# A change to a kernel

A Trainium2 kernel in raw Bass. Each change is traced through the code before it is run; then its result is given, and at the end why.

## The inputs

From the reference program:

~~~python
D_MODEL = 1024
BATCH = 1
SEQ = 256
DEPTH = 1
HEAD_DIM = 64
RMS_EPS = 1e-6
NEG_INF = -1e30
ATTN_SCALE = HEAD_DIM ** -0.5
POOL_WIDTH = 512
POOL_GROUPS = 4
POOL_GROUP_DIM = POOL_WIDTH // POOL_GROUPS
POOL_WINDOWS = (2, 4, 8, 16)
SWA_Q_HEADS = 8
SWA_KV_HEADS = 2
SWA_GROUP = SWA_Q_HEADS // SWA_KV_HEADS
SWA_WINDOW = 128
SWA_BLOCK = 128
SWA_WIDTH = SWA_Q_HEADS * HEAD_DIM
SWA_KV_WIDTH = SWA_KV_HEADS * HEAD_DIM
MOBA_HEADS = 8
MOBA_BLOCK = 256
MOBA_TOPK = 3
MOBA_Q_CHUNK = 64
MOBA_WIDTH = MOBA_HEADS * HEAD_DIM
N_BRANCH = 3
IN_SIZES = (POOL_WIDTH, POOL_WIDTH,
            SWA_WIDTH, SWA_KV_WIDTH, SWA_KV_WIDTH, SWA_WIDTH,
            MOBA_WIDTH, MOBA_WIDTH, MOBA_WIDTH, MOBA_WIDTH,
            N_BRANCH * D_MODEL)
IN_WIDTH = sum(IN_SIZES)
N_FOX_HEADS = 8
N_SB_HEADS = 8
FOX_WIDTH = N_FOX_HEADS * HEAD_DIM
SB_WIDTH = N_SB_HEADS * HEAD_DIM
N_GROUPS = 4
EXPERTS_PER_GROUP = 4
N_EXPERTS = N_GROUPS * EXPERTS_PER_GROUP
TOP_K_EXPERTS = 2
N_MOD = 6
def setup_inputs(seed=0):
    out = dict(first_inputs(seed))
    for name, value in second_inputs(seed + 1).items():
        if name != "x":
            out[name + "_2"] = value
    return out
def setup_inputs(seed=0):
    import zlib
    import numpy as np
    out = dict(_drawn_inputs(seed))
    spreads = {}
    factors = {'sink_logits': 8.0,
     'ada_b_2': 3.33,
     'norm1_g_2': 8.0,
     'b_forget_2': 8.0,
     'norm2_g_2': 5.529,
     'router_group_b_2': 8.0,
     'router_expert_b_2': 8.0,
     'final_g_2': 2.802}
    for name, (base, spread) in spreads.items():
        noise = np.random.default_rng([zlib.crc32(name.encode()), seed]).standard_normal(out[name].shape)
        drawn = base * np.exp(spread * noise) if base else spread * noise
        out[name] = jnp.asarray(drawn.astype(out[name].dtype))
    for name, factor in factors.items():
        out[name] = (out[name] * factor).astype(out[name].dtype)
    return out
~~~

## The kernel

This version passes the check below. Parts that the changes do not touch are left out, as marked.

~~~python
from contextlib import ExitStack
import numpy as np
import concourse.bass as bass
from concourse import mybir
F32 = mybir.dt.float32
F32R = mybir.dt.float32r
I32 = mybir.dt.int32
ALU = mybir.AluOpType
ACT = mybir.ActivationFunctionType
X = mybir.AxisListType.X
LN_EXP, SILU_SET = "natural_log_exp_and_others", "silu_and_others"
P = 128
T = 256
TT = T // P
D = 1024
KD = D // P
HD = 64
W512 = 512
# ... lines 19 to 25 left out
SLOTS = 64
# ... lines 27 to 31 left out
SPLIT = 4
POOL_FROM = 1
FIRST = ("cv",)
PIECES = (1, 0, 2, 3)
ADA_EARLY = 8
IN1 = dict(ax=0, az=512, bq=1024, bkv=1536, bz=1792, cq=2304, ck=2816, cv=3328, cz=3840, gate=4352)
IN2 = dict(qa=0, ka=512, va=1024, fa=1536, qb=1544, kb=2056, vb=2568, gate=3080)
VEC = {}
# ... lines 40 to 42 left out
    VEC[_name] = slice(_at, _at + _n)
    _at += _n
N_VEC = _at
CON = {}
# ... lines 47 to 69 left out
def plan():
    steps = []
    unit = lambda *u: steps.append(("unit",) + u)
    def unit_and_heads(u, n):
        if n == 2:
            steps.append(("begin",) + u)
            heads(todo)
        unit(*u)
# ... lines 78 to 87 stand in the diff
        if ada_due:
            unit("mod", ada_due.pop(0))
        if ada and not mod_only:
# ... lines 91 to 106 left out
    for name in ("cz", "bz", "az", "ax", "cq", "ck"):
        unit("fm", name, 0)
        unit("fm", name, 1)
        if name in ("ax", "ck"):
            some_ada()
# ... lines 112 to 119 stand in the diff
    for n, (u, entering) in enumerate(seq):
        unit_and_heads(u, entering)
# ... lines 122 to 131 stand in the diff
            some_ada()
    assert not todo
    steps += [("sigmoid", 16), ("y_split", "b"), ("fa_split",), ("y_split_low", "b")]
# ... lines 135 to 173 left out
            some_ada()
    some_ada(mod_only=True)
    unit("fa",)
# ... lines 177 to 184 stand in the diff
           (("proj", "f", 0, 1), 1), (("proj", "f", 1, 0), 0), (("proj", "f", 1, 1), 0)]
    for u, n in seq:
        unit_and_heads(u, n)
# ... lines 188 to 218 left out
    split = []
    for s in steps:
        split += [c for c in chunk_of(s) if c[0] != "ada" and c not in split]
    places, before = [], {}
# ... lines 223 to 231 left out
    for m, (place, first_use) in enumerate(places):
        if split[m] == FIRST:
            continue
        for i, q in enumerate(PIECES):
            at = min([place + i * (first_use - place) // (2 * SPLIT)] + [p for p, _ in places[m + 1:m + 2]])
# ... lines 237 to 240 left out
    steps = [x for i, s in enumerate(steps) for x in before.get(i, []) + [s]]
# ... lines 242 to 277 left out
def last_reader(chunk, first=False):
# ... lines 279 to 288 left out
    return slots, loads, uses, sorted((at, s) for s, at in enumerate(free))
SLOTS_OF_CHUNKS, LOADS_OF_SLOT, DENSE_LOADS, SLOTS_LEFT = place_chunks()
# ... lines 291 to 302 left out
def two_block_kernel(nc, a, out):
# ... lines 304 to 308 left out
    with ExitStack() as ctx:
        def sb(name, shape, dt=F32):
            return ctx.enter_context(nc.sbuf_tensor(name, shape, dt))
        def sem(name):
            return ctx.enter_context(nc.semaphore(name))
        rounded = {}
        def two_names(name, shape):
            at = -(-nc.sbuf_base // 32) * 32
            t = sb(name, shape)
# ... lines 318 to 332 stand in the diff
        probT = attn[:, 2:4, :]
        stat = sb("stat", [P, 10, 9])
        hstat = sb("hstat", [P, 2, 12])
        mod = sb("mod", [P, 2 * N_MOD, 4])
        aff = sb("aff", [P, 2, KD])
        c_wide = sb("c_wide", [P, KD, 32])
# ... lines 339 to 345 stand in the diff
        xn = gate_tm[:, 0]
# ... lines 347 to 352 stand in the diff
        fm4 = lambda at: work[:, at:at + 1024].rearrange("p (n t) -> p n t", n=4)
        y_high = dict(c=fm4(0), b=fm4(1024), a=fm4(2048), f=fm4(0), s=fm4(1024))
        y_low = {br: mixed[:, i] for br, i in dict(c=0, b=1, a=2, f=0, s=1).items()}
# ... lines 356 to 359 left out
        qm, km, vm, qs = fm4(0), fm4(1024), tm2(2048), fm4(3072)
        kb2, vb2 = gates[:, 16:20, :], gates[:, 20:24, :].rearrange("p k t -> p (k t)").rearrange("p (t n) -> p t n", t=TT)
        kvs = work[:, 4096:4608]
        soft = mixed[:, 2, 0:3, :].rearrange("p k t -> p (k t)").rearrange("p (b n) -> p b n", b=2)
# ... lines 364 to 376 left out
        unit_bank, o_bank, score_bank, trans_bank = bank[0:3], bank[3], bank[4:6], bank[6:8]
        out_bank = bank[0:4]
        gu_bank, x_bank = bank[4:6], bank[6:8]
        cs = lambda name: con[:, CON[name]]
        ident, ones = cs("ident"), cs("ones")
        x_loaded = [sem(f"x_loaded{t}") for t in range(TT)]
        ident_loaded = sem("ident_loaded")
        con_loaded = sem("con_loaded")
# ... lines 385 to 416 left out
        scores_done = sem("scores_done")
        scores_masked = sem("scores_masked")
        max_ready = sem("max_ready")
        exp_done = sem("exp_done")
        probs_ready = sem("probs_ready")
        pt_done = sem("pt_done")
        stick_ready = sem("stick_ready")
        pt_evicted = sem("pt_evicted")
        o_done = sem("o_done")
        o_evicted = sem("o_evicted")
# ... lines 427 to 432 stand in the diff
        sel_ready = sem("sel_ready")
        rounds_ready = sem("rounds_ready")
        dve_chain = sem("dve_chain")
# ... lines 436 to 460 left out
        def evicted(u):
            return (act_evicted if evictor(u) == "act" else dve_evicted), evict_count(u)
# ... lines 463 to 505 left out
        def _(sp):
# ... lines 507 to 516 left out
            first = slot(FIRST).rearrange("p (k n) -> p k n", n=W512)
            for q in pieces(FIRST):
                rows = slice(q * KD // SPLIT, (q + 1) * KD // SPLIT)
                sp.dma_start(first[:, rows, :], chunk_source(FIRST)[:, rows, :]).then_inc(first_loaded[q], 16)
            for n, c in enumerate(CHUNKS):
# ... lines 522 to 525 left out
                at, last_use = SLOTS_OF_CHUNKS[n]
# ... lines 527 to 604 left out
        def _(pe):
# ... lines 606 to 621 left out
            def unit(n, u, halves):
# ... lines 623 to 690 left out
                elif kind == "proj":
                    _, br, t, half = u
# ... lines 693 to 698 left out
                elif kind == "mT":
                    _, blk, t, half = u
                    pe.wait_ge(*evicted(("proj", "a" if blk == 1 else "s", t, half)))
# ... lines 702 to 704 left out
                elif kind == "wout":
                    _, blk, t, half = u
                    w = parts(("wout", blk, half), W512)
                    pe.wait_ge(*evicted(("mT", blk, t, 1)))
# ... lines 709 to 712 left out
                elif kind == "FT":
                    pe.wait_ge(fox_ready, 1)
# ... lines 715 to 717 left out
                elif kind == "logit":
                    t = u[1]
                    for k in range(KD):
                        if k % 4 == 0:
                            pe.wait_ge(*evicted(("hT", 2, t, k // 4)))
# ... lines 723 to 735 left out
            def operands(h):
                if h < 8:
# ... lines 738 to 800 stand in the diff
                                        skip_group_check=True)
            rank_bank = (len(UNITS) - 1) % 3
            EARLY_RESIDUALS = [i for i in range(4) if i != rank_bank][-2:]
            n, begun = 0, False
            for s in STEPS:
                if s == ("unit", "rank"):
                    pe.wait_ge(o_evicted, 16)
                    pe.wait_ge(act_evicted, evict_count([u for u in UNITS if evictor(u) == "act"][-1]))
                    pe.wait_ge(*evicted(("logit", 1)))
# ... lines 810 to 911 left out
        def _(act_e):
            links = [0]
            def link(ins):
                links[0] += 1
                ins.then_inc(act_chain, 1)
                act_e.wait_ge(act_chain, links[0])
# ... lines 918 to 1005 left out
            def probs(h):
                s = score[:, h % 2, :]
                if h < 24:
                    st = hstat[:, h % 2, :]
                    act_e.wait_ge(max_ready, h + 1)
                    if 8 <= h < 16:
                        nc.scalar.activation(st[:, 4:6], st[:, 0:2], ACT.Exp, bias=vec[:, VEC["sink"]][:, h - 8:h - 7])
                    nc.scalar.activation(s[:, 0:P], s[:, 0:P], ACT.Exp, bias=st[:, 0:1], accum_out=st[:, 2:3])
                    nc.scalar.activation(s[:, P:384], s[:, P:384], ACT.Exp, bias=st[:, 1:2], accum_out=st[:, 3:4])\
                      .then_inc(exp_done, 1)
                else:
                    z = soft[:, h % 2, :]
                    act_e.wait_ge(scores_masked, h + 1)
                    if h >= 26:
                        act_e.wait_ge(pt_done, h - 1)
                    else:
                        act_e.wait_ge(unit_done, UNITS.index(("proj", "a", 1, 1)) + 1)
                    link(nc.scalar.activation(z, s, ACT.Abs))
                    link(nc.scalar.activation(z, z, ACT.Exp, scale=-1.0))
                    nc.scalar.activation(z, z, ACT.Ln, bias=1.0).then_inc(exp_done, 1)
# ... lines 1026 to 1032 stand in the diff
                else:
                    act_e.wait_ge(stick_ready, h - 23)
                    nc.scalar.activation(probT[:, h % 2, :], score[:, h % 2, :], ACT.Exp).then_inc(pt_evicted, 1)
            def sigmoid(first_tile):
                block = 2 if first_tile < 16 and gates_made[0] >= 3 else 1
                units = [u for u in UNITS if u[0] == "tm" and u[1] in [f"{'gh'[block - 1]}{first_tile // 4 + i}" for i in range(2)]]
# ... lines 1039 to 1045 left out
            def split(c, q):
# ... lines 1047 to 1054 left out
                nc.scalar.activation(as_rounded(high(c)[:, piece]), src[:, piece], ACT.Copy).then_inc(chunk_hi, 1)
            def y_split(br):
                if br == "a":
                    act_e.wait_ge(*evicted(("mix", 1)))
                act_e.wait_ge(o_evicted, dict(a=4, c=4, b=8, f=12, s=16)[br])
                nc.scalar.activation(as_rounded(y_high[br]), y_low[br], ACT.Copy).then_inc(y_hi, 1)
            def load_final_g(i):
                if i == 0:
# ... lines 1063 to 1069 stand in the diff
                act_e.wait_ge(small_loaded, 16 * 3)
                nc.scalar.activation(as_rounded(fa_hi[:, :, :]), fa_w[:, :, :], ACT.Copy).then_inc(fa_hi_ready, 1)
            def logf():
# ... lines 1073 to 1075 left out
                nc.scalar.activation(fox[:, 1, :], fox[:, 2, :], ACT.Ln, bias=1.0).then_inc(fox_log, 1)
            n = 0
            for s in STEPS:
                if s[0] == "unit":
                    unit(n, s[1:])
                    n += 1
                elif s[0] == "norm":
# ... lines 1083 to 1092 stand in the diff
                    act_e.wait_ge(group_shifted, 1)
                    nc.scalar.activation(rt[:, 100:140], rt[:, 100:140], ACT.Exp).then_inc(group_exp, 1)
            def xg_half(it):
# ... lines 1096 to 1105 left out
            with act_e.Fori(0, rounds) as r:
                with act_e.Fori(0, PAIRS) as pair:
                    it = r * PAIRS + pair
                    for e in range(2):
                        act_e.wait_ge(gu_done, it * 2 + e + 1)
                        nc.scalar.activation(sil[HD:P, e, :], gu_bank[e][0:HD, :], ACT.Silu).then_inc(silu_done, 1)
# ... lines 1112 to 1116 left out
                    for half in range(2):
# ... lines 1118 to 1123 left out
                        nc.scalar.activation(as_rounded(y_high_pair[:, cols]), y_pair[:, cols], ACT.Copy).then_inc(y_high_ready, 1)
# ... lines 1125 to 1127 left out
        def _(pool_e):
            for s in STEPS:
                if s[0] == "split" and not low_on_dve(*s[1:]):
                    _, c, q = s
# ... lines 1132 to 1136 left out
        def _(dve):
            v = nc.vector
            links = [0]
            def link(ins):
                links[0] += 1
                ins.then_inc(dve_chain, 1)
                dve.wait_ge(dve_chain, links[0])
            dve.wait_ge(c_exp, 1)
            link(v.tensor_scalar(c_tmp[:, 1, :], c_tmp[:, 0, :], 1.0, None, ALU.add))
            link(v.reciprocal(c_tmp[:, 0, :], c_tmp[:, 1, :]))
# ... lines 1147 to 1153 stand in the diff
                dve.wait_ge(half_sumsq_ready, HALF_NORMS.index((n, t)) + 1)
                v.tensor_scalar(s[:, 8:9], s[:, 6:7], 1.0 / D, EPS, ALU.mult, ALU.add).then_inc(half_mean_ready, 1)
            def norm(n, t):
# ... lines 1157 to 1163 left out
                v.tensor_scalar(s[:, 1:2], s[:, 0:1], 1.0 / D, eps, ALU.mult, ALU.add).then_inc(ms_ready, 1)
# ... lines 1165 to 1178 left out
                else:
# ... lines 1180 to 1186 left out
                    v.tensor_scalar(xn[:, t, :], x_res[:, t, :], rstd, None, ALU.mult).then_inc(xn_ready, 1)
            def unit(n, u):
# ... lines 1189 to 1202 left out
                if kind == "hT" and u[1] == 0:
                    _, _, t, half = u
                    rows, cols = slice(4 * half, 4 * half + 4), slice(t * P, (t + 1) * P)
                    last = v.tensor_tensor(as_rounded(hT_lo[:, rows, cols]), b.rearrange("p (k t) -> p k t", k=4),
                                           was_rounded(hT[:, rows, cols]), ALU.subtract)
                elif kind == "hT":
                    _, norm_i, t, half = u
# ... lines 1210 to 1220 left out
                    if norm_i == 1:
                        link(last)
                        rows = slice(4 * half, 4 * half + 4), slice(t * P, (t + 1) * P)
                        last = v.tensor_tensor(as_rounded(hT_lo[:, rows[0], rows[1]]), hT_lo[:, rows[0], rows[1]],
                                               was_rounded(hT[:, rows[0], rows[1]]), ALU.subtract)
                elif kind == "mT":
                    _, blk, t, half = u
# ... lines 1228 to 1242 left out
                elif kind == "mod":
                    c = u[1]
                    if c // 2 in (2, 5):
                        dve.wait_ge(gate_rows_loaded, 16)
                        row = gate_rows[:, c // 2 == 5, (c % 2) * W512:(c % 2 + 1) * W512]
# ... lines 1248 to 1251 left out
                elif kind == "proj":
                    _, br, t, half = u
                    place = dict(c=2, b=1, a=0, f=0, s=1)
                    at = lambda br: gate_tm[:, place[br], t, half * W512:(half + 1) * W512]
# ... lines 1256 to 1261 left out
                elif kind == "wout":
                    _, blk, t, half = u
# ... lines 1264 to 1266 left out
                    else:
                        dve.wait_ge(dve_evicted, evict_count(u) - 1)
                        link(v.tensor_tensor(tmp, b[:, :], gate_rows[:, 0, half * W512:(half + 1) * W512], ALU.mult))
                        last = v.tensor_tensor(x, x, tmp, ALU.add)
                elif kind == "logit":
# ... lines 1272 to 1278 stand in the diff
                    pos = rt[:, 300:336].rearrange("p (t e) -> p t e", t=TT)
                    sel = rt[:, 0:32].rearrange("p (t e) -> p t e", t=TT)
                    link(v.scalar_tensor_tensor(pos[:, :, 0:16], b[:, 0:32].rearrange("p (t e) -> p t e", t=TT), 1.0,
# ... lines 1282 to 1286 left out
            def pool():
                dve.wait_ge(*evicted(("fm", "ax", 1)))
# ... lines 1289 to 1302 left out
            def split_low(c, q):
# ... lines 1304 to 1307 left out
            def y_split_low(br):
                dve.wait_ge(y_hi, Y_SPLITS.index(br) + 1)
                v.tensor_tensor(as_rounded(y_low[br]), y_low[br], was_rounded(y_high[br]), ALU.subtract).then_inc(y_split_done, 1)
            def fa_split():
                dve.wait_ge(fa_hi_ready, 1)
                v.tensor_tensor(as_rounded(fa_w[:, :, :]), fa_w[:, :, :], was_rounded(fa_hi[:, :, :]), ALU.subtract).then_inc(fa_split_done, 1)
            def mods(i):
                c = (2, 8)[i]
                dve.wait_ge(*evicted(("mod", c + 1)))
# ... lines 1317 to 1329 stand in the diff
                    else:
                        dve.wait_ge(pt_evicted, h - 1)
                mask = cs("mask_causal" if h < 8 or 16 <= h < 24 else "mask_swa" if h < 16 else "mask_strict")
                if 16 <= h < 24:
                    v.scalar_tensor_tensor(s[:, 0:P], b[:, 0:P], foxT[:, 0, h - 16:h - 15], mask[:, 0:P], ALU.add, ALU.add)
                    v.scalar_tensor_tensor(s[:, P:384], b[:, P:384], foxT[:, 1, h - 16:h - 15], mask[:, P:384], ALU.add, ALU.add)\
# ... lines 1336 to 1374 stand in the diff
            def logf():
                dve.wait_ge(fox_log, 1)
# ... lines 1377 to 1382 stand in the diff
                more = rt[:, scratch:scratch + 16 * n].rearrange("p (n i j) -> p n i j", n=n, i=4)
                same = rt[:, scratch + 16 * n:scratch + 32 * n].rearrange("p (n i j) -> p n i j", n=n, i=4)
                tie = cs("tie").rearrange("p (i j) -> p i j", i=4).unsqueeze(1).to_broadcast([P, n, 4, 4])
                v.tensor_tensor(more, other, own, ALU.is_gt)
                link(v.tensor_tensor(same, other, own, ALU.is_equal))
                link(v.tensor_tensor(same, same, tie, ALU.mult))
# ... lines 1389 to 1395 stand in the diff
            def route():
                dve.wait_ge(*evicted(("logit", 1)))
                fours = TT + TT * 4
# ... lines 1399 to 1413 left out
                v.tensor_tensor(sel, two, top.unsqueeze(2).to_broadcast([P, 8, 4]), ALU.mult).then_inc(sel_ready, 1)
# ... lines 1415 to 1430 left out
            def slots():
                dve.wait_ge(*evicted(("rank",)))
# ... lines 1433 to 1438 left out
                v.tensor_scalar(n_rounds[:, :], r[:, 3:4], 1.0, None, ALU.add).then_inc(rounds_ready, 1)
# ... lines 1440 to 1442 left out
            def columns(ap, pair):
                return ap[:, :, bass.ds(pair * 2, 2)].unsqueeze(3).to_broadcast([P, TT, 2, SLOTS])
            n = 0
            for s in STEPS:
# ... lines 1447 to 1454 stand in the diff
                for k in range(4, KD):
                    last = v.tensor_scalar(xg[:, k, :], x_bank[1][:, (k - 4) * P:(k - 3) * P], aff[:, 1, k:k + 1],
                                           mod[:, 7, k - 4:k - 3], ALU.mult, ALU.add)
# ... lines 1458 to 1460 left out
            def combined(it, pair, first=False):
# ... lines 1462 to 1464 left out
                v.tensor_tensor(combine, onehot, columns(comb, pair), ALU.mult).then_inc(combine_ready, 1)
            def slots_turned(it, odd):
                dve.wait_ge(combT_done, it + 1)
                turned = x_bank[0][:, 0:T]
                for e in range(2):
                    v.tensor_reduce(weight[HD:P, e:e + 1], turned[e * SLOTS:(e + 1) * SLOTS, :], X, ALU.add)
                v.tensor_scalar(as_rounded(slotT[odd]), turned, 0.0, None, ALU.not_equal).then_inc(slotT_ready, 1)
# ... lines 1472 to 1477 left out
            v.tensor_copy(as_rounded(y_high_pair), y_pair).then_inc(y_high_ready, 2)
            dve.wait_ge(y_high_ready, 2)
            v.tensor_tensor(as_rounded(y_pair), y_pair, was_rounded(y_high_pair), ALU.subtract).then_inc(y_ready, 2)
            def expert_pair(it, pair, odd):
                dve.wait_ge(gather_done, it * 2 + 2)
                dve.wait_ge(combine_ready, it + 1)
                v.tensor_tensor(onehot, iota, columns(pos, pair + 1), ALU.is_equal).then_inc(onehot_ready, 1)
                combined(it + 1, pair + 1)
                for e in range(2):
                    dve.wait_ge(silu_done, it * 2 + e + 1)
                    v.scalar_tensor_tensor(act[e * SLOTS:(e + 1) * SLOTS, :], sil[HD:P, e, :], weight[HD:P, e:e + 1],
                                           gu_bank[e][HD:P, :], ALU.mult, ALU.mult).then_inc(act_ready, 1)
# ... lines 1490 to 1492 left out
                for e in range(2):
                    dve.wait_ge(down_done, it * 2 + e + 1)
                    rows = slice(e * SLOTS, (e + 1) * SLOTS)
# ... lines 1496 to 1505 left out
            with dve.Fori(0, rounds) as r:
# ... lines 1507 to 1510 left out
                v.tensor_scalar(pos, pos, -float(SLOTS), None, ALU.add).then_inc(pos_moved, 1)
                dve.wait_ge(pos_moved, r + 1)
            for t in range(TT):
                norm(4, t)
def by_partition(w):
    return np.ascontiguousarray(w.reshape(-1, P, w.shape[1]).transpose(1, 0, 2).reshape(P, -1))
# ... lines 1517 to 1530 stand in the diff
    else:
        w, at = ((inp["w_in"], IN1["gate"]) if c[0][0] == "g" else (inp["w_in_2"], IN2["gate"]))
        at += W512 * int(c[0][1])
    return w[0][:, at:at + W512]
def kernel(**inputs):
    import concourse.bacc as bacc
    from concourse.bass_utils import run_bass_kernel_spmd
    inp = {k: np.asarray(v) for k, v in inputs.items()}
    columns = lambda v: v.reshape(-1, P).T
    rows = lambda v: np.broadcast_to(v.reshape(1, -1), (P, v.size))
    forget = np.zeros((P, 1), np.float32)
    forget[0:8, 0] = inp["b_forget_2"][0]
# ... lines 1543 to 1549 stand in the diff
    arrays["chunks"] = np.stack([by_partition(chunk_weights(inp, c)) for c in WIDE_CHUNKS])
    arrays["w_bkv"] = by_partition(chunk_weights(inp, ("bkv",)))
    for n in ("expert_w_gate_2", "expert_w_up_2", "expert_w_down_2"):
# ... lines 1553 to 1567 left out
~~~

## The check

Each version is built for the chip and then run in the instruction-level simulator with its race detector on. The run must end, and the outputs must be finite and agree with the reference within bounds. A version can fail by a data race, a semaphore race, a deadlock, NaN or inf, wrong values, a read of memory that it has not written, or a refusal by the build. The simulator fills memory that was never written with NaN and refuses most reads of bytes that still belong to an earlier tile.

## Change 1, to the kernel above

~~~diff
--- before.py
+++ after.py
@@ -78,10 +78,14 @@
         heads(todo, min(n, 1))
     def heads(todo, n=1):
         for _ in range(n):
-            h = todo.pop(0)
-            for kind, g in (("S", h), ("T", h - 1), ("V", h - 2)):
-                if first <= g < last:
-                    steps.append((kind, g))
+            steps.extend(todo.pop(0))
+    def pairs_of_heads(first):
+        turns = [[("S", first), ("P", first)], []]
+        for p in range(first, first + 8):
+            more = p + 1 < first + 8
+            turns.append([("S", p + 1)] * more + [("T", p)] + [("P", p + 1)] * more)
+            turns.append([("V", p)])
+        return turns
     ada = list(range(2 * N_MOD))
     ada_due = []
     def some_ada(mod_only=False):
@@ -112,8 +116,7 @@
         if name == "ax":
             steps.append(("pool",))
     steps.append(("load_final_g", 0))
-    first, last = 0, 16
-    todo = list(range(0, 18))
+    todo = pairs_of_heads(0)
     seq = [(("fm", "bq", 0), 1), (("fm", "bq", 1), 1), (("bkv",), 1), (("mix", 0), 0), (("mix", 1), 0)]
     seq += [(("tm", f"g{i}", t), 2 if (i, t) in ((2, 0), (3, 0), (0, 0)) else 1) for i in (4, 5, 2, 3, 0, 1) for t in range(TT)]
     low_due = None
@@ -122,10 +125,10 @@
         if low_due:
             steps.append(("y_split_low", low_due))
             low_due = None
-        if n == 10:
+        if n == 11:
             steps.append(("y_split", "c"))
             low_due = "c"
-        if n == 11:
+        if n == 12:
             steps.append(("y_split", "a"))
             low_due = "a"
         if u in (("bkv",), ("tm", "g5", 1), ("tm", "g3", 1)):
@@ -177,8 +180,7 @@
     steps.append(("logf",))
     unit("fm", "qb", 0)
     unit("FT",)
-    first, last = 16, 32
-    todo = list(range(16, 34))
+    todo = pairs_of_heads(8)
     seq = [(("fm", "qb", 1), 1), (("fm", "kb", 0), 1), (("fm", "kb", 1), 2), (("tm", "h0", 0), 1),
            (("tm", "h0", 1), 2), (("tm", "h1", 0), 1), (("tm", "h1", 1), 2), (("tm", "h2", 0), 1),
            (("tm", "h2", 1), 2), (("tm", "h3", 0), 1), (("tm", "h3", 1), 2), (("proj", "f", 0, 0), 1),
@@ -318,15 +320,15 @@
             rounded[name] = nc.alloc_sbuf_tensor_at(name + "_rounded", shape, F32R, offset=at)
             return t
         shared = dict(hT=[P, KD, T], work=[P, 6656], mixed=[P, 3, 4, T],
-                      gates=[P, 24, T], fa_w=[P, KD, 8], fa_hi=[P, KD, 8], x_res=[P, TT, D])
+                      gates=[P, 24, T], fa_w=[P, KD, 8], fa_hi=[P, KD, 8], x_res=[P, TT, D],
+                      sig=[P, 2, W512], fox_pick=[40, 8])
         ring = [two_names(f"ring{i}", [P, CHUNK]) for i in range(RING + 2)]
-        hT, work, mixed, gates, fa_w, fa_hi, x_res = (two_names(n, shape) for n, shape in shared.items())
+        hT, work, mixed, gates, fa_w, fa_hi, x_res, sig, fox_pick = (two_names(n, shape) for n, shape in shared.items())
         as_rounded = lambda ap: bass.AP(rounded[ap.tensor.name], ap.offset, ap.ap)
         was_rounded = lambda ap: as_rounded(ap).bitcast(F32)
         con = sb("con", [P, N_CON])
         vec = sb("vec", [P, N_VEC])
         gate_rows = sb("gate_rows", [P, 2, D])
-        sig = sb("sig", [P, 2, W512])
         ada_acc = sb("ada_acc", [P, W512])
         attn = sb("attn", [P, 4, 384])
         score = attn[:, 0:2, :]
@@ -339,7 +341,6 @@
         c_tmp = sb("c_tmp", [P, 2, KD])
         pw = sb("pw", [P, 4, P])
         rt_w = sb("rt_w", [P, KD, 20])
-        fox_neg_ident = sb("fox_neg_ident", [8, 8])
         foxT = sb("foxT", [P, TT, 8])
         n_rounds = sb("n_rounds", [P, 1], I32)
         gate_tm = gates[:, :, :].rearrange("p k t -> p (k t)").rearrange("p (b t f) -> p b t f", b=3, t=TT)
@@ -347,6 +348,7 @@
         fin_g = sig[:, :, :].rearrange("p h n -> p (h n)")
         norm_rows = fin_g
         fox = sig[0:8, :, :].rearrange("p h n -> p (h n)").rearrange("p (r t) -> p r t", r=4)
+        fox_split = sig[0:40, 0, 0:384]
         tmp = attn[:, :, :].rearrange("p b n -> p (b n)")[:, D:D + W512]
         junk = attn[:, :, :].rearrange("p b n -> p (b n)")[:, 0:D]
         hT_lo = work[:, 4608:6656].rearrange("p (k t) -> p k t", k=KD)
@@ -427,6 +429,7 @@
         fox_abs = sem("fox_abs")
         fox_log = sem("fox_log")
         fox_ready = sem("fox_ready")
+        fox_split_done = sem("fox_split_done")
         mods_ready = sem("mods_ready")
         group_shifted = sem("group_shifted")
         group_exp = sem("group_exp")
@@ -738,63 +741,71 @@
                     lo = HD * (h % 2)
                     return qm[lo:lo + HD, h // 2], km[lo:lo + HD, h // 2], [vm[:, t, h * HD:(h + 1) * HD] for t in range(TT)]
                 if h < 16:
-                    g = (h - 8) // 4
-                    lo = HD * g
-                    return (qs[lo:lo + HD, (h - 8) % 4], kvs[lo:lo + HD, 0:T],
-                            [kvs[:, T + t * P + g * HD:T + t * P + (g + 1) * HD] for t in range(TT)])
+                    lo = HD * (h % 2)
+                    return (qs[lo:lo + HD, (h - 8) // 2], kvs[lo:lo + HD, 0:T],
+                            [kvs[:, T + t * P + lo:T + t * P + lo + HD] for t in range(TT)])
                 i = h % 8
                 lo = HD * (i % 2)
                 q, k, v = (qm, km, vm) if h < 24 else (qs, kb2, vb2)
                 return q[lo:lo + HD, i // 2], k[lo:lo + HD, i // 2], [v[:, t, i * HD:(i + 1) * HD] for t in range(TT)]
-            def wait_operands(h):
-                if h in (0, 8, 16, 24):
+            def wait_operands(p):
+                if p % 4 == 0:
                     for u in ((("fm", "cq", 1), ("fm", "ck", 1)), (("fm", "bq", 1), ("bkv",)),
-                              (("fm", "qa", 1), ("fm", "ka", 1), ("FT",)), (("fm", "qb", 1), ("fm", "kb", 1)))[h // 8]:
+                              (("fm", "qa", 1), ("fm", "ka", 1), ("FT",)), (("fm", "qb", 1), ("fm", "kb", 1)))[p // 4]:
                         pe.wait_ge(*evicted(u))
-            def scores(h):
-                wait_operands(h)
-                if h >= 2:
-                    pe.wait_ge(scores_masked, h - 1)
-                b = score_bank[h % 2]
-                q, k, _ = operands(h)
-                if h < 24:
-                    fox_head = 16 <= h
+                if p == 8:
+                    pe.wait_ge(fox_split_done, 1)
+            def scores(p):
+                wait_operands(p)
+                if p:
+                    pe.wait_ge(scores_masked, 2 * p)
+                pair = [(score_bank[h % 2],) + operands(h)[0:2] for h in (2 * p, 2 * p + 1)]
+                if p < 12:
+                    fox_pair = 8 <= p
+                    if fox_pair:
+                        for h in (2 * p, 2 * p + 1):
+                            nc.tensor.matmul(score_bank[h % 2][:, 0:384],
+                                             as_rounded(fox_pick[:, h - 16:h - 15]).to_broadcast([40, P]),
+                                             as_rounded(fox_split), start=True, stop=False, skip_group_check=True)
                     for t, (lo, n) in enumerate(((0, P), (P, T))):
-                        last = nc.tensor.matmul(b[:, lo:lo + n], q[:, t * P:(t + 1) * P], k[:, 0:n],
-                                                start=True, stop=not fox_head)
-                        if fox_head:
-                            row = fox_neg_ident[:, h - 16:h - 15].to_broadcast([8, P])
-                            last = nc.tensor.matmul(b[:, lo:lo + n], row, fox[:, 2, 0:n], start=False, stop=True)
+                        for b, q, k in pair:
+                            last = nc.tensor.matmul(b[:, lo:lo + n], q[:, t * P:(t + 1) * P], k[:, 0:n],
+                                                    start=not fox_pair, stop=True, skip_group_check=True)
                 else:
-                    nc.tensor.matmul(b[:, 0:T], k[:, 0:P], q[:, 0:T], start=True, stop=True)
-                    last = nc.tensor.matmul(b[:, T:T + P], k[:, P:T], q[:, P:T], start=True, stop=True)
+                    for b, q, k in pair:
+                        nc.tensor.matmul(b[:, 0:T], k[:, 0:P], q[:, 0:T], start=True, stop=True)
+                    for b, q, k in pair:
+                        last = nc.tensor.matmul(b[:, T:T + P], k[:, P:T], q[:, P:T], start=True, stop=True)
                 last.then_inc(scores_done, 1)
-            def turn(h):
-                b = trans_bank[h % 2]
-                if h >= 2:
-                    pe.wait_ge(pt_evicted, h - 1)
-                pe.wait_ge(probs_ready, h + 1)
-                if h < 24:
-                    for j in range(3):
-                        last = nc.tensor.transpose(b[:, j * P:(j + 1) * P], score[:, h % 2, j * P:(j + 1) * P], ident)
-                else:
-                    nc.tensor.matmul(b[:, 0:384], cs("suffix"), soft[:, h % 2, :], start=True, stop=False,
+            def turn(p):
+                for h in (2 * p, 2 * p + 1):
+                    b = trans_bank[h % 2]
+                    if p:
+                        pe.wait_ge(pt_evicted, h - 1)
+                    pe.wait_ge(probs_ready, h + 1)
+                    if p < 12:
+                        for j in range(3):
+                            last = nc.tensor.transpose(b[:, j * P:(j + 1) * P], score[:, h % 2, j * P:(j + 1) * P], ident)
+                    else:
+                        nc.tensor.matmul(b[:, 0:384], cs("suffix"), soft[:, h % 2, :], start=True, stop=False,
+                                         skip_group_check=True)
+                        last = nc.tensor.matmul(b[:, P:T], ones[:, 0:P], soft[:, h % 2, T:T + P], start=False, stop=True,
+                                                skip_group_check=True)
+                    last.then_inc(pt_done, 1)
+            def values(p):
+                if p % 4 == 0:
+                    pe.wait_ge(*evicted((("tm", "cv", 1), ("bkv",), ("tm", "va", 1), ("tm", "vb", 1))[p // 4]))
+                if p:
+                    pe.wait_ge(o_evicted, p)
+                pe.wait_ge(pt_evicted, 2 * p + 2)
+                pair = [(h % 2, o_bank[HD * (h % 2):HD * (h % 2) + HD, :], operands(h)[2]) for h in (2 * p, 2 * p + 1)]
+                for at, o, v in pair:
+                    nc.tensor.matmul(o[:, 0:T], v[0], probT[:, at, 0:T], start=True, stop=False,
                                      skip_group_check=True)
-                    last = nc.tensor.matmul(b[:, P:T], ones[:, 0:P], soft[:, h % 2, T:T + P], start=False, stop=True,
+                for at, o, v in pair:
+                    last = nc.tensor.matmul(o[:, P:T], v[1], probT[:, at, T:T + P], start=False, stop=True,
                                             skip_group_check=True)
-                last.then_inc(pt_done, 1)
-            def values(h):
-                if h in (0, 8, 16, 24):
-                    pe.wait_ge(*evicted((("tm", "cv", 1), ("bkv",), ("tm", "va", 1), ("tm", "vb", 1))[h // 8]))
-                if h % 2 == 0 and h >= 2:
-                    pe.wait_ge(o_evicted, h // 2)
-                pe.wait_ge(pt_evicted, h + 1)
-                _, _, v = operands(h)
-                o = o_bank[HD * (h % 2):HD * (h % 2) + HD, :]
-                nc.tensor.matmul(o[:, 0:T], v[0], probT[:, h % 2, 0:T], start=True, stop=False,
-                                 skip_group_check=True)
-                nc.tensor.matmul(o[:, P:T], v[1], probT[:, h % 2, T:T + P], start=False, stop=True,
-                                 skip_group_check=True).then_inc(o_done, 1)
+                last.then_inc(o_done, 1)
             def residual(n):
                 t, half = n // 2, n % 2
                 return nc.tensor.matmul(out_bank[n], ident, x_res[:, t, half * W512:(half + 1) * W512], start=True, stop=True,
@@ -1026,7 +1037,7 @@
             def turned(h):
                 act_e.wait_ge(pt_done, h + 1)
                 if h >= 2:
-                    act_e.wait_ge(o_done, h - 1)
+                    act_e.wait_ge(o_done, h // 2)
                 if h < 24:
                     nc.scalar.activation(probT[:, h % 2, :], trans_bank[h % 2][:, 0:384], ACT.Copy)\
                       .then_inc(pt_evicted, 1)
@@ -1063,7 +1074,7 @@
                     act_e.wait_ge(*evicted(SILU_UNITS[-1]))
                     act_e.dma_start(fin_g, a["fin1"]).then_inc(fin1_loaded, 16)
                 else:
-                    act_e.wait_ge(scores_done, 24)
+                    act_e.wait_ge(scores_done, 12)
                     act_e.wait_ge(scores_masked, 24)
                     act_e.dma_start(fin_g, a["fin2"]).then_inc(fin2_loaded, 16)
             def fa_split():
@@ -1083,10 +1094,12 @@
                     norm(s[1], s[2])
                 elif s[0] in ("norm_half", "sigmoid", "split", "y_split", "fa_split", "load_final_g"):
                     dict(norm_half=norm_half, load_final_g=load_final_g, sigmoid=sigmoid, split=split, y_split=y_split, fa_split=fa_split)[s[0]](*s[1:])
-                elif s[0] == "S":
-                    probs(s[1])
+                elif s[0] == "P":
+                    probs(2 * s[1])
+                    probs(2 * s[1] + 1)
                 elif s[0] == "T":
-                    turned(s[1])
+                    turned(2 * s[1])
+                    turned(2 * s[1] + 1)
                 elif s[0] == "logf":
                     logf()
                 elif s[0] == "route":
@@ -1147,7 +1160,7 @@
             link(v.memset(c_wide[:, :, :], 0.0))
             v.tensor_tensor(c_wide[:, :, 0], c_tmp[:, 0, :], vec[:, VEC["c"]], ALU.mult).then_inc(c_ready, 1)
             dve.wait_ge(ident_loaded, 16)
-            v.tensor_scalar(fox_neg_ident[:, :], ident[0:8, 0:8], -1.0, None, ALU.mult)
+            v.scalar_tensor_tensor(as_rounded(fox_pick[:, :]), ident[0:40, 0:8], -1.0, ident[0:40, 32:40], ALU.mult, ALU.subtract)
             norms_on_xn = [0]
             def norm_half(n, t):
                 s = stat[:, NORMS.index((n, t)), :]
@@ -1272,7 +1285,7 @@
                     t = u[1]
                     rb = vec[:, VEC["router_b"]]
                     if t == 0:
-                        dve.wait_ge(o_done, 32)
+                        dve.wait_ge(o_done, 16)
                     v.tensor_tensor(rt[:, 32 + 4 * t:36 + 4 * t], b[:, 0:4], rb[:, 0:4], ALU.add)
                     last = v.tensor_tensor(rt[:, 40 + 16 * t:56 + 16 * t], b[:, 4:20], rb[:, 4:20], ALU.add)
                 elif kind == "rank":
@@ -1317,13 +1330,9 @@
                 g = vec[:, VEC["norm1_g" if i == 0 else "norm2_g"]]
                 v.scalar_tensor_tensor(aff[:, i, :], mod[:, c:c + 2, :].rearrange("p c j -> p (c j)"), 1.0, g,
                                        ALU.add, ALU.mult).then_inc(mods_ready, 1)
-            def probs(h):
+            def masked(h):
                 s = score[:, h % 2, :]
-                st = hstat[:, h % 2, :]
                 b = score_bank[h % 2]
-                dve.wait_ge(scores_done, h + 1)
-                if h == 0:
-                    dve.wait_ge(con_loaded, 16)
                 if h >= 2:
                     if h - 2 < 24:
                         dve.wait_ge(pt_done, h - 1)
@@ -1336,39 +1345,49 @@
                      .then_inc(scores_masked, 1)
                 else:
                     v.tensor_tensor(s, b[:, 0:384], mask, ALU.add).then_inc(scores_masked, 1)
-                dve.wait_ge(scores_masked, h + 1)
-                if h < 24:
-                    ins = v.tensor_reduce(st[:, 0:1], s[:, 0:P], X, ALU.max, negate=True)
-                    ins = v.tensor_reduce(st[:, 1:2], s[:, P:384], X, ALU.max, negate=True)
-                    if 8 <= h < 16:
-                        link(ins)
-                        link(v.tensor_scalar(st[:, 8:9], vec[:, VEC["sink"]][:, h - 8:h - 7], -1.0, None, ALU.mult))
-                        ins = v.tensor_scalar(st[:, 0:2], st[:, 0:2], st[:, 8:9], None, ALU.min)
-                    ins.then_inc(max_ready, 1)
+            def probs(p):
+                dve.wait_ge(scores_done, p + 1)
+                if p == 0:
+                    dve.wait_ge(con_loaded, 16)
+                pair = (2 * p, 2 * p + 1)
+                for h in pair:
+                    masked(h)
+                for h in pair:
+                    s, st = score[:, h % 2, :], hstat[:, h % 2, :]
+                    dve.wait_ge(scores_masked, h + 1)
+                    if h < 24:
+                        ins = v.tensor_reduce(st[:, 0:1], s[:, 0:P], X, ALU.max, negate=True)
+                        ins = v.tensor_reduce(st[:, 1:2], s[:, P:384], X, ALU.max, negate=True)
+                        if 8 <= h < 16:
+                            link(ins)
+                            link(v.tensor_scalar(st[:, 8:9], vec[:, VEC["sink"]][:, h - 8:h - 7], -1.0, None, ALU.mult))
+                            ins = v.tensor_scalar(st[:, 0:2], st[:, 0:2], st[:, 8:9], None, ALU.min)
+                        ins.then_inc(max_ready, 1)
+                for h in pair:
+                    s, st = score[:, h % 2, :], hstat[:, h % 2, :]
                     dve.wait_ge(exp_done, h + 1)
-                    if 8 <= h < 16:
-                        link(v.tensor_tensor(st[:, 2:4], st[:, 2:4], st[:, 4:6], ALU.add))
-                    link(v.reciprocal(st[:, 6:8], st[:, 2:4]))
-                    v.tensor_scalar(s[:, 0:P], s[:, 0:P], st[:, 6:7], None, ALU.mult)
-                    v.tensor_scalar(s[:, P:384], s[:, P:384], st[:, 7:8], None, ALU.mult).then_inc(probs_ready, 1)
-                else:
-                    dve.wait_ge(exp_done, h + 1)
-                    z = soft[:, h % 2, :]
-                    v.scalar_tensor_tensor(z, s, 0.0, z, ALU.max, ALU.add).then_inc(probs_ready, 1)
-            def turned(h):
-                if h >= 24:
-                    dve.wait_ge(pt_done, h + 1)
-                    s = score[:, h % 2, :]
-                    v.tensor_tensor(s, s, trans_bank[h % 2][:, 0:384], ALU.subtract).then_inc(stick_ready, 1)
-            def outputs(h):
-                if h % 2 == 0:
-                    return
-                dve.wait_ge(o_done, h + 1)
-                mixer = (0, 1, 0, 1)[h // 8]
-                y = mixed[:, mixer, (h % 8) // 2, :]
-                if h < 16:
-                    if h in (1, 9):
-                        dve.wait_ge(*evicted(("fm", "cz" if h == 1 else "bz", 1)))
+                    if h < 24:
+                        if 8 <= h < 16:
+                            link(v.tensor_tensor(st[:, 2:4], st[:, 2:4], st[:, 4:6], ALU.add))
+                        link(v.reciprocal(st[:, 6:8], st[:, 2:4]))
+                        v.tensor_scalar(s[:, 0:P], s[:, 0:P], st[:, 6:7], None, ALU.mult)
+                        v.tensor_scalar(s[:, P:384], s[:, P:384], st[:, 7:8], None, ALU.mult).then_inc(probs_ready, 1)
+                    else:
+                        z = soft[:, h % 2, :]
+                        v.scalar_tensor_tensor(z, s, 0.0, z, ALU.max, ALU.add).then_inc(probs_ready, 1)
+            def turned(p):
+                for h in (2 * p, 2 * p + 1):
+                    if h >= 24:
+                        dve.wait_ge(pt_done, h + 1)
+                        s = score[:, h % 2, :]
+                        v.tensor_tensor(s, s, trans_bank[h % 2][:, 0:384], ALU.subtract).then_inc(stick_ready, 1)
+            def outputs(p):
+                dve.wait_ge(o_done, p + 1)
+                mixer = (0, 1, 0, 1)[p // 4]
+                y = mixed[:, mixer, p % 4, :]
+                if p < 8:
+                    if p in (0, 4):
+                        dve.wait_ge(*evicted(("fm", "cz" if p == 0 else "bz", 1)))
                     v.tensor_tensor(y, o_bank[:, 0:T], y, ALU.mult).then_inc(o_evicted, 1)
                 else:
                     v.tensor_copy(y, o_bank[:, 0:T]).then_inc(o_evicted, 1)
@@ -1377,6 +1396,14 @@
                 link(v.scalar_tensor_tensor(fox[:, 3, :], fox[:, 0, :], 0.0, fox[:, 1, :], ALU.min, ALU.subtract))
                 v.tensor_tensor_scan(fox[:, 2, :], ones[0:8, 0:1].to_broadcast([8, T]), fox[:, 3, :], 0.0, ALU.mult, ALU.add)\
                  .then_inc(fox_ready, 1)
+                link(v.memset(fox_split, 0.0))
+                dve.wait_ge(fox_ready, 1)
+                high_at, low_at = fox_split[0:8], fox_split[32:40]
+                v.tensor_copy(as_rounded(high_at[:, 0:P]), fox[:, 2, 0:P])
+                link(v.tensor_copy(as_rounded(high_at[:, P:384]), fox[:, 2, :]))
+                v.tensor_tensor(as_rounded(low_at[:, 0:P]), fox[:, 2, 0:P], was_rounded(high_at[:, 0:P]), ALU.subtract)
+                v.tensor_tensor(as_rounded(low_at[:, P:384]), fox[:, 2, :], was_rounded(high_at[:, P:384]), ALU.subtract)\
+                 .then_inc(fox_split_done, 1)
             def ranks(dst, logits, n, scratch):
                 other = logits.unsqueeze(2).to_broadcast([P, n, 4, 4])
                 own = logits.unsqueeze(3).to_broadcast([P, n, 4, 4])
@@ -1389,7 +1416,7 @@
                 link(v.tensor_tensor(more, more, same, ALU.add))
                 link(v.tensor_reduce(dst, more, X, ALU.add))
             def zero():
-                dve.wait_ge(o_done, 32)
+                dve.wait_ge(o_done, 16)
                 v.memset(y_pair, 0.0).then_inc(gated_ready, 2)
                 link(v.memset(slotT[1], 0.0))
                 v.tensor_copy(as_rounded(slotT[1]), slotT[1]).then_inc(slotT_ready, 1)
@@ -1447,8 +1474,8 @@
                 if s[0] == "unit":
                     unit(n, s[1:])
                     n += 1
-                elif s[0] not in ("begin", "split", "y_split", "sigmoid", "load_final_g"):
-                    dict(norm_half=norm_half, split_low=split_low, y_split_low=y_split_low, fa_split=fa_split, norm=norm, S=probs, T=turned, V=outputs, pool=pool, mods=mods, logf=logf,
+                elif s[0] not in ("begin", "S", "split", "y_split", "sigmoid", "load_final_g"):
+                    dict(norm_half=norm_half, split_low=split_low, y_split_low=y_split_low, fa_split=fa_split, norm=norm, P=probs, T=turned, V=outputs, pool=pool, mods=mods, logf=logf,
                          zero=zero, route=route, slots=slots)[s[0]](*s[1:])
             def xg_half(it):
                 dve.wait_ge(gather_done, it * 2 + 2)
@@ -1517,14 +1544,16 @@
 def chunk_weights(inp, c):
     if c[0] == "ada":
         w, at = inp["ada_w_2"], c[1] * W512
+    elif c == ("proj", "b"):
+        return inp["w_proj_b"][0].reshape(2, 4, HD, D).transpose(1, 0, 2, 3).reshape(W512, D)
     elif c[0] == "proj":
-        return inp[dict(a="w_proj_a", b="w_proj_b", c="w_proj_c", f="w_branch_fox_2", s="w_branch_sb_2")[c[1]]][0]
+        return inp[dict(a="w_proj_a", c="w_proj_c", f="w_branch_fox_2", s="w_branch_sb_2")[c[1]]][0]
     elif c[0] == "wout":
         w, at = inp[("w_out", "w_out_2")[c[1] - 1]], c[2] * W512
     elif c[0] == "bkv":
         return inp["w_in"][0][:, IN1["bkv"]:IN1["bkv"] + 256]
-    elif c[0] == "bq":
-        w = inp["w_in"][0][:, IN1["bq"]:IN1["bq"] + W512]
+    elif c[0] in ("bq", "bz"):
+        w = inp["w_in"][0][:, IN1[c[0]]:IN1[c[0]] + W512]
         return w.reshape(D, 2, 4, HD).transpose(0, 2, 1, 3).reshape(D, W512)
     elif c[0] in IN1 or c[0] in IN2:
         w, at = (inp["w_in"], IN1[c[0]]) if c[0] in IN1 else (inp["w_in_2"], IN2[c[0]])
@@ -1543,7 +1572,7 @@
     router_b = np.concatenate([inp["router_group_b_2"][0], inp["router_expert_b_2"][0]])
     vec = np.concatenate([np.full((P, 1), EPS, np.float32), columns(inp["norm_g"]), columns(inp["norm1_g_2"]), columns(inp["norm2_g_2"]),
                           columns(inp["c_2"]), columns(inp["pool_scale"]), columns(inp["ada_b_2"]), forget,
-                          rows(inp["sink_logits"]), rows(router_b)], 1)
+                          rows(inp["sink_logits"].reshape(2, 4).T), rows(router_b)], 1)
     ada_b = inp["ada_b_2"].reshape(N_MOD, D)
     arrays = {n: np.ascontiguousarray(inp[n]) for n in ("x", "pool_w")}
     arrays["con"] = constants()
~~~

### Trace

**Step 1. The diff, hunk by hunk.**
- `plan()`: `pairs_of_heads(first)` makes turns of S, P, T, V per pair p. The y_split points move from n = 10, 11 to n = 11, 12.
- Second-block `todo` becomes `pairs_of_heads(8)`.
- Allocation: `sig` and the new `fox_pick` [40, 8] get two names; `fox_neg_ident` goes; `fox_split` = `sig[0:40, 0, 0:384]`; semaphore `fox_split_done` is new.
- PE: `operands` for heads 8..15, `scores`, `turn`, `values` work by pair on `score_bank`, `trans_bank`, `o_bank`. `scores_done` and `o_done` now count pairs.
- ACT: `turned` waits `o_done` at h // 2, `fin2` waits `scores_done` 12, and P and T call both heads.
- DVE: `fox_pick` is written; `masked`, `probs`, `turned`, `outputs` are split; `logf` fills `fox_split`; the waits for `o_done` 32 become 16.
- Host: `bq`, `bz`, `w_proj_b` and the sink order.

**Step 2. Turns.** `pairs_of_heads(0)` gives [S0,P0], [], [S1,T0,P1], [V0], ..., [S7,T6,P7], [V6], [T7], [V7]: 2 + 16 = 18 turns. The first `seq` enters 3 + 0 + 0 + 4 + 3 + 3 + 3 + 2 = 18, so `assert not todo` holds. V3 is turn index 9. After n = 9, nine turns are taken; after n = 10, ten. `y_split c` at n = 11 follows V3 and its wait `c=4` on `o_evicted` is reachable.

**Step 3. Do scores and masks lock or race?** PE `scores(0)` needs no mask. `scores(1)` waits `scores_masked` 2, given by P0, which precedes it. DVE P1 runs `masked(2)`, which waits `pt_done` 1, and `masked(3)`, which waits 2; PE T0 comes before P1 and needs `probs_ready` 1 and 2, from P0. Middle, p = 8: `scores(8)` waits 16. Last, p = 15: it waits 30, then DVE `masked(30)` waits `pt_evicted` 29 and `masked(31)` waits 30, supplied by ACT T14. ACT T14 needs `stick_ready` 6 and 7 for h = 29 and its neighbour: h − 23 is 5 for h = 28 and 6 for h = 29. (The numbers are therefore 5 and 6, not 6 and 7.) DVE `turned(14)` gives exactly these before P15. No cycle.

**Step 4. Max and exponent.** DVE issues both maxima of a pair before waiting for `exp_done`. ACT waits `max_ready` h + 1 for each, so head 2p can start after the first. For heads from 24 ACT waits `scores_masked`; both masks are issued before DVE waits. `soft` slot reuse at h = 26 waits `pt_done` 25, so head 24's matmuls are finished. `hstat` rows are rewritten two heads later, after DVE's own `exp_done` wait.

**Step 5. probT and o_bank.** ACT `turned(2)` waits `o_done` 1, meaning V0 for both heads; `turned(3)` also 1; `turned(31)` waits 15, V14. `values(p)` waits `pt_evicted` 2p + 2 and `o_evicted` p, and `outputs(p)` adds one. The increment sits on the odd head's last matmul; the Trainium skill's TensorE page says matmuls finish in program order, so it covers the even head too. Totals are 16, matching `logit`, `zero` and `rank`.

**Step 6. Accumulation in o_bank.** Even start=True writes partitions 0..63, odd start=True 64..127. Does the second clear the first's bits? The skill's PSUM page limits the zero region to the quadrants written, so quadrants 0 and 1 keep theirs. The P:T matmuls then add. Column tiles may share a bank.

**Step 7. Accumulation in score banks.** Without fox, each half is a complete start=True write; clearing bits leaves the earlier columns' data. With fox, the pick matmul covers columns 0:384 with start=True, stop=False, and q·k adds over 0:128 and 128:384, where every bit is set. The even head uses rows 0..63 into bank 4 and the odd rows 64..127 into bank 5, so concurrent row tiles hit separate banks. One pair deserves care: the odd pick matmul reads rows 0..39 into bank 5, and the odd q·k reads rows 64..127 into bank 5. Between them stands the even q·k on rows 0..63, which must follow the pick in the same rows, and matmuls start in order. The streams are thereby separated, although a drain tail is not excluded on paper. The former order put these two kinds of matmul directly next to each other in one bank.

**Step 8. fox_pick.** `ident[0:40, 0:8] * -1.0 - ident[0:40, 32:40]` gives −1 at (c, c) and (32 + c, c), and zero elsewhere. Both inputs start at partition 0. It follows `ident_loaded`, and PE sees it through the later `fox_split_done` from the same engine. Indices h − 16 run 0..7.

**Step 9. fox_split bytes.** `fox` rows 0..3 lie at columns 0, 256, 512, 768; the split covers 0:384, hence row 0 and half of row 1. Their last reader, the linked scalar_tensor_tensor, has completed. Row 2, which FT and the copies read, is untouched. The memset reaches rows 8..31, so the 40-row contraction meets no NaN from 0 × garbage. Copies wait `fox_ready` for the scan; the low parts come after `link`. The low subtraction has both inputs at partition 0 and output at 32, a legal start. Shapes are 128 and 256 columns on both sides.

Rows 8..31 are written only under the float32 name while PE reads the rounded one; zero is unchanged by rounding and the bytes are shared. `zero()` does follow a memset with a rounding copy, which hints at a builder rule on float32r producers; the Trainium skill does not say, so this stays a remaining risk. The rounded name does have float32r writers over rows 0..7 and 32..39.

**Step 10. Value of the bias.** The sum is −(high + low) over keys 0:128 and then 0:256, matching the layout 0:P for the first query tile and P:384 for the second. The low part is itself rounded, leaving an error far below the scores' scale. `fin2` overwrites `sig` only after `scores_done` 12 (pair 11) and `scores_masked` 24. Its step position is left out; those counts now arrive at local turn 6, no later than before.

**Step 11. Head order.** Position 2j + g stands for head 4g + j. `bq` gives column block (j, g), matching `qs[lo, (h-8)//2]`; K and V use g through `lo`. Output row is tile j, half g. `bz` and `w_proj_b` take the same (j, g) order; the sink's `reshape(2, 4).T` flattened is (j, g). All five agree.

**Step 12. Operands overwritten.** y_high c, b and a reuse `qm`, `km`, `vm`. c and a wait `o_evicted` 4, after every score and value of pairs 0..3; b waits 8. SBUF space swaps a 32-byte row for a 32-byte row.

**Step 13. Left-out lines.** PE's dispatch of steps, `chunk_of`, and any further wait on `scores_done` or `o_done` are not printed. A stale per-head count there would hang, but none is shown.

**Step 14. Weighing.** No printed line leads to a failure. The riskiest new access is PE's rounded read of 40 rows of `sig`, closed by `link(v.memset(fox_split, 0.0))` and `pe.wait_ge(fox_split_done, 1)`. The remaining risks are a builder refusal over the memset's dtype and an unseen count. The forecast is a pass.

Verdict before the run: it passes the check (chance of passing: 77 in 100).

### Result

The version read memory that it had not written, or went out of bounds.

~~~text
RuntimeError: Attempt to read data for sbuf tensor sig_rounded_63 (id: 35) accessed memory that's potentially conflicting with
  - sig (line 313, 
~~~

## Trying a fix

Step 9 found it: `sig_rounded_63` is the rounded name behind `as_rounded(fox_split)`, and line 313 is `sb`'s allocation of `sig`. Rows 8..31 last belong to `sig`. They need a rounded producer, as `zero()` gives `slotT[1]`. The message is cut after line 313.

~~~diff
--- before.py
+++ after.py
@@ -1398,4 +1398,5 @@
                  .then_inc(fox_ready, 1)
                 link(v.memset(fox_split, 0.0))
+                link(v.tensor_copy(as_rounded(fox_split), fox_split))
                 dve.wait_ge(fox_ready, 1)
                 high_at, low_at = fox_split[0:8], fox_split[32:40]
~~~

The copy writes all 40 rows and 384 columns under the rounded name, after the linked memset and before the high and low parts, so the matmul's read finds only rounded bytes. No other semaphore total changes, since `link` counts for itself. Row 2 of `fox` at column 512 keeps its name. What remains is a second fault hidden behind this one, such as a race at the score banks or over rows 8..39 of `sig`; a pass is likelier. Chance of passing: 82 in 100.

The patched version failed with a data race.

~~~text
PsumBankConflict: PSUM bank conflict (core 0): PE WRITE(psum) and the earlier PE WRITE(psum) both use PSUM bank 5, partitions 0-31, and nothing orders them: the earlier instruction is PE instruction #2010 and engine PE is only synchronized with PE instructions through #1960. PSUM collision: two Tensor Engine matmuls from different row tiles (stationary operands at SBUF partitions 0 and 64, tiling mode 64x128) write the same PSUM bank quadrant (partitions 0-127 and 0-127) without ordering. The PE array runs different row tiles of one tiling mode concurrently; on trn2 this is NRT error 1004 (PSUM_COLLISION) at 4 or more fp32 columns per matmul and silently wrong sums at 1-2 columns. Order the two with a semaphore wait, or put them on different banks. (neuron-cc's scheduler fences such pairs, in a pass concourse does not run; Tile serializes the accesses to each PSUM bank.)
[cut]
~~~

### A second try, on top of the first

The first fault is gone: the rounded read no longer stops the run, and a second one it hid now shows, the pair of matmuls that step 7 doubted. The earlier write is the odd head's pick, whose `fox_pick` operand starts at partition 0. The later is its q·k with `q` at partition 64. Both use bank 5, `score_bank[1]`. The 40-row pick needs a 64-row tile, so both run in mode 64x128; the removed one had 8 rows. The even q·k between them orders nothing: PE is synchronized only through #1960, the pick likely being #2010. The even head keeps to one row tile, and the next pair's picks wait for `scores_masked`. A completion wait between picks and q·k suffices, without copying the fox rows to partition 64.

~~~diff
--- before.py
+++ after.py
@@ -431,4 +431,5 @@
         fox_ready = sem("fox_ready")
         fox_split_done = sem("fox_split_done")
+        fox_picked = sem("fox_picked")
         mods_ready = sem("mods_ready")
         group_shifted = sem("group_shifted")
@@ -765,7 +766,9 @@
                     if fox_pair:
                         for h in (2 * p, 2 * p + 1):
-                            nc.tensor.matmul(score_bank[h % 2][:, 0:384],
-                                             as_rounded(fox_pick[:, h - 16:h - 15]).to_broadcast([40, P]),
-                                             as_rounded(fox_split), start=True, stop=False, skip_group_check=True)
+                            last = nc.tensor.matmul(score_bank[h % 2][:, 0:384],
+                                                    as_rounded(fox_pick[:, h - 16:h - 15]).to_broadcast([40, P]),
+                                                    as_rounded(fox_split), start=True, stop=False, skip_group_check=True)
+                        last.then_inc(fox_picked, 1)
+                        pe.wait_ge(fox_picked, p - 7)
                     for t, (lo, n) in enumerate(((0, P), (P, T))):
                         for b, q, k in pair:
~~~

The odd pick, last of its pair, raises `fox_picked` on completion, and PE waits before any q·k of that pair. Pairs 8 to 11 wait for 1 to 4, each supplied just before, so the wait cannot lock. `last` is reassigned before `scores_done`. One more semaphore is taken, whose total is not printed. A third fault, in values or in a later step, could still be hidden; a pass is likelier. Chance of passing: 87 in 100.

The patched version passed the check.

The run confirms both patches together, each needed to get past its message; nothing was run on a chip. The rounding copy rewrites the same zeros and satisfies the name check. The `fox_picked` wait cures the unordered bank writes. It also holds the even q·k, which needs no wait. Waiting just before the first odd q·k would also order the pair (not run).

## Why change 1 failed

Two rules decide the case. The first comes from the first message: the simulator refuses most reads through one tensor of bytes last written through another, and this matmul's read is one of them. Before the change the fox rows and `fox_neg_ident` had one name each, so no read could cross names. For this fault the repair only satisfies the checker. Both names cover the same bytes, zero rounds to zero, and `fox_split_done` orders the memset before the PE. A chip would read the same zeros (not run).

The second comes from the second message: two matmuls from different row tiles of one tiling mode, writing one bank and quadrant, need a completion wait or an explicit drain between them, or different banks. Issue order is not enough. Before the change the fox matmul contracted over 8 rows, which likely gave it another tiling mode than the 64-row q·k, and the rule speaks of row tiles of one mode. Widened to 40 rows, it runs in the same mode as the q·k, 64x128, as the message shows. This fault is one for the chip too: error 1004 at 4 or more fp32 columns per matmul, by the same message.

The trace in hindsight. Step 9 had the first place: "Rows 8..31 are written only under the float32 name while PE reads the rounded one". It then leaned on "zero is unchanged by rounding and the bytes are shared". That answers for the chip but not for a check that follows names. Step 14 closed the access with the memset, the very line at fault, and feared from that line only a builder refusal. Its sentence "No printed line leads to a failure" is false: the memset and the two kinds of matmul in `scores` are printed. The pattern in `zero()`, a `v.memset(slotT[1], 0.0)` followed by a copy through `as_rounded`, and the two tensors allocated over one offset, pointed to it.

Step 7 found the second pair, named the drain tail and still let it pass: "The streams are thereby separated". The second run contradicts that. The even q·k keeps issue order, but the odd q·k may start just behind it while the odd pick drains. The step also compared the pair with the former order without asking which tiling mode each contraction length gives.

To carry over. When a buffer has two names over the same bytes and a read through one name is widened, list for every row in the operand which name wrote it last. A memset under the other name does not count for this simulator, even where its value is the same in both types. When a matmul's contraction is widened, recheck its row tile and tiling mode against each other matmul into the same bank and quadrant: different row tiles of one mode need a completion wait or an explicit drain between them, or different banks.
